# A change to a kernel

A Trainium2 kernel in raw Bass. Each change is traced through the code before it is run; then its result is given, and at the end why.

## The inputs

From the reference program:

~~~python
D_MODEL = 1024
BATCH = 1
SEQ = 1024
DEPTH = 1
GRID_W = 64
CTX_LEN = 256
D_FOURIER = 256
FOURIER_GROUPS = 4
D_CONV = 256
CONV_WIDTH = 31
N_NA_HEADS = 8
NA_HEAD_DIM = 64
D_NA = N_NA_HEADS * NA_HEAD_DIM
WIN_ROWS = 8
WIN_COLS = 16
QKV_START = D_FOURIER + 2 * D_CONV
KV_START = QKV_START + D_NA
D_IN = QKV_START + 3 * D_NA
D_MIX = D_FOURIER + D_CONV + D_NA
D_FF = 4 * D_MODEL
N_MOD = 6
RMS_EPS = 1e-6
LN_EPS = 1e-5
HEAD_DIM = 64
POOL_WIDTH = D_MODEL // 4
POOL_WINDOWS = (2, 4, 8, 16)
POOL_GROUPS = len(POOL_WINDOWS)
POOL_GROUP_DIM = POOL_WIDTH // POOL_GROUPS
ATTN_WIDTH = D_MODEL - POOL_WIDTH
ATTN_HEADS = ATTN_WIDTH // HEAD_DIM
DILATION_CFG = ((128, 1), (512, 4), (2048, 16))
N_DIL = len(DILATION_CFG)
HEADS_PER_DIL = ATTN_HEADS // N_DIL
ATTN_OUT_WIDTH = HEADS_PER_DIL * HEAD_DIM
IN_PROJ_WIDTH = POOL_WIDTH + 3 * ATTN_WIDTH
OUT_PROJ_WIDTH = POOL_WIDTH + ATTN_OUT_WIDTH
ROT_DIM = HEAD_DIM // 4
ROPE_THETA = 500000.0
D_FF_2 = 11 * D_MODEL // 4
def setup_inputs(seed=0):
    out = dict(first_inputs(seed))
    for name, value in second_inputs(seed + 1).items():
        if name != "x":
            out[name + "_2"] = value
    return out
def setup_inputs(seed=0):
    import zlib
    import numpy as np
    out = dict(_drawn_inputs(seed))
    spreads = {}
    factors = {'norm1_g': 2.893,
     'conv_dw_b': 8.0,
     'conv_norm_g': 4.961,
     'conv_norm_b': 23.723,
     'conv_pw_b': 8.0,
     'na_rpb': 8.0,
     'b_pool_2': 5.262,
     'conv_b_2': 8.0}
    for name, (base, spread) in spreads.items():
        noise = np.random.default_rng([zlib.crc32(name.encode()), seed]).standard_normal(out[name].shape)
        drawn = base * np.exp(spread * noise) if base else spread * noise
        out[name] = __import__('jax').numpy.asarray(drawn.astype(out[name].dtype))
    for name, factor in factors.items():
        out[name] = (out[name] * factor).astype(out[name].dtype)
    return out
~~~

## The kernel

This version passes the check below. Parts that the changes do not touch are left out, as marked.

~~~python
import math
from contextlib import ExitStack
import numpy as np
import concourse.bass as bass
from concourse import mybir
F32 = mybir.dt.float32
F32R = mybir.dt.float32r
I32 = mybir.dt.int32
ACT = mybir.ActivationFunctionType
ALU = mybir.AluOpType
AX = mybir.AxisListType
P = 128
SEQ = 1024
D = 1024
KT = D // P
TT = SEQ // P
CTX = 256
CT = CTX // P
HALF = 512
GRID_W = 64
HEADS = 8
PAIRS = HEADS // 2
DH = 64
SCALE = DH ** -0.5
D_FF = 4 * D
# ... lines 26 to 40 left out
GROUPS = 3
GH = 4
HEAD_AT = [0, 2, 1, 3]
D_FF2 = 2816
# ... lines 45 to 50 stand in the diff
        ("conv_norm_b", 2), ("conv_pw_b", 2), ("b_pool_2", 2), ("pool_scale_2", 2),
        ("conv_w_2", 66), ("conv_b_2", 22)]
VROW = {}
# ... lines 54 to 124 left out
def bass_two_blocks(nc, a, out):
    with ExitStack() as ctx:
        base = -(-nc.sbuf_base // 32) * 32
        def at(name, kb, shape, dt=F32):
            return nc.alloc_sbuf_tensor_at("b_" + name, shape, dt, offset=base + int(kb * 1024))
        sems = {}
        def sem(name):
            if name not in sems:
                sems[name] = ctx.enter_context(nc.semaphore("s_" + name))
            return sems[name]
        PS = ctx.enter_context(nc.psum_tensor("ps_all", [P, 8, HALF], F32))
        def bank2(b):
            return PS[:, b:b + 2, :].rearrange("p b n -> p (b n)")
# ... lines 138 to 146 left out
        def vec(name, t=0, n=1):
            return vcol[:, bass.ds(t + VROW[name], n)]
# ... lines 149 to 157 left out
        mod1, modc, mod2 = small(48), small(16), small(48)
# ... lines 159 to 163 left out
        st_m, st_m2, st_neg, st_d, st_d2, st_r = (small(2) for _ in range(6))
# ... lines 165 to 189 left out
        ks = [at(f"ks{s}", 95 + 5 * s, [P, SEQ + CTX]) for s in range(2)]
# ... lines 191 to 197 left out
        ao = at("ao", 163, [P, TT, HEADS * DH])
# ... lines 199 to 203 left out
        hn_l = at("hn_l", 151, [P, KT, SEQ], F32R)
        hid_h = at("hid_h", 39, [P, 2, 2, SEQ], F32R)
        hid_l = at("hid_l", 55, [P, 2, 2, SEQ], F32R)
# ... lines 207 to 216 stand in the diff
        pos = at("pos", 95, [P, SEQ], I32)
        ang = at("ang", 99, [P, SEQ])
        turn = at("turn", 103, [P, SEQ])
        turn_i = at("turn_i", 107, [P, SEQ], I32)
        v2 = at("v2", 95, [P, GROUPS * TT, 256])
# ... lines 222 to 228 left out
        wp = at("wp", 85, [P, 2, P])
        s2 = [at(f"sc2{s}", 15 + 4 * s, [P, GH, 256]) for s in range(2)]
# ... lines 231 to 237 stand in the diff
        cwn = at("cwn", 32, [P, TT, GROUPS, GH])
        cden = at("cden", 15.75, [P, TT, GH])
        csum = at("csum", 16, [P, TT, GH, DH])
        cterm = at("cterm", 24, [P, TT, GH, DH])
# ... lines 242 to 244 left out
        gbuf = at("gbuf", 7, [P, 2, SEQ])
        gelu = at("gelu", 15, [P, 2, SEQ])
# ... lines 247 to 253 stand in the diff
        st_rr = small(4)
        def vpad_edges(side):
            lo = 0 if side == 0 else PADT + SEQ
            return vpad[:, :, lo:lo + PADT]
        o_rows = nc.dram_tensor("o_rows", [GROUPS, SEQ, ROWW], F32, kind="Internal").ap()
# ... lines 259 to 262 left out
        CH1 = D_FF // (2 * P)
        U_WIN2 = U_FF1 + 2 * CH1
# ... lines 265 to 267 left out
        C_FF1, C_FF2 = 0, CH1
# ... lines 269 to 272 left out
        up_evac = sem("up_evac")
# ... lines 274 to 278 left out
        def carry(eng):
            eng.sem_inc(sem("carried"), 1)
        def load_up(sp, u, w, m, slot, raw_n, kt=KT, dn_before=None):
# ... lines 282 to 286 left out
            sp.dma_start(w_raw[:, slot, 0:kt * P].rearrange("p (k f) -> p k f", k=kt),
                         up_src(w, bass.ts(m, P))).then_inc(raw_in[slot], 16)
        def load_dn(sp, d, w, row, slot, u_before):
            sp.wait_ge(up_full, u_before)
            carry(sp)
            sp.dma_start(w_raw[:, slot, :], w[bass.ts(row, P), :]).then_inc(raw_in[slot], 16)
# ... lines 293 to 311 left out
        def mul_up(pe, u, slot, xh, xl, kt=KT, extra=None):
            pe.wait_ge(up_full, u + 3)
            pe.wait_ge(up_evac, u + 1)
# ... lines 315 to 337 left out
        nsem = {s: sem("norm_" + s) for s in ("sq", "sums", "root", "rstd", "diag", "bc", "hn", "mod", "high", "low")}
        def norm_scalar(act, n, src):
            n8, n1 = KT * NORMS[n], NORMS[n]
            for k in range(KT):
                if k >= 2:
                    act.wait_ge(nsem["sums"], n8 + k - 1)
                act.activation(nsq[:, k % 2, :], src[:, k, :], ACT.Square).then_inc(nsem["sq"], 1)
# ... lines 345 to 347 left out
        def norm_tensor(pe, n):
            n8, n1 = KT * NORMS[n], NORMS[n]
            for k in range(KT):
                pe.wait_ge(nsem["sq"], n8 + k + 1)
# ... lines 352 to 360 left out
        def norm_vector(dve, n):
            n8, n1 = KT * NORMS[n], NORMS[n]
            dve.wait_ge(nsem["root"], n1 + 1)
            dve.reciprocal(rstd8, root8).then_inc(nsem["rstd"], 1)
# ... lines 365 to 393 left out
        def _(sp):
# ... lines 395 to 406 left out
            with sp.Fori(0, 4) as i:
                for s in range(2):
                    load_up(sp, i * 2 + K0 + s, w_in, i * 2 + K0 + s, s, None)
                for b in range(2):
                    for k in range(KT):
                        s = k % 2
                        sp.wait_ge(sem("ada1_used"), i * 16 + b * KT + k + 1)
                        sp.dma_start(ada_ring1[:, s, :], a["ada_w"][bass.ts(k, P),
                                     bass.ds(i * 1024 + 2048 + b * 512, 512)]).then_inc(sem(f"ada1_in{s}"), 16)
            sp.dma_start(rpb_rows, bass.AP(a["rpb"].tensor, 0, [[0, GRID_W], [1, RPB_LEN]])).then_inc(sem("rpb_in"), 16)
# ... lines 417 to 425 left out
            for p in range(PAIRS):
# ... lines 427 to 429 left out
                for h in range(2):
                    for par in range(2):
                        off = RPB_PAD + (2 * p + h) * RPB_ROWS * RPB_COLS + (1 - par) * RPB_COLS + RPB_COLS // 2
                        src = bass.AP(rpb_rows.tensor, off, [[RPB_LEN - 1, GRID_W], [RPB_COLS, BIAS_ROWS], [1, GRID_W]])
                        dst = tb[s][par * GRID_W:(par + 1) * GRID_W, h, :].rearrange("p (r c) -> p r c", c=GRID_W)
                        sp.dma_start(dst, src).then_inc(sem(f"bias_in{s}"), 16)
            sp.wait_ge(sem("na_out"), 4)
            for m in range(2):
                sp.dma_start(xslab[:, m, :, :], a["x"].rearrange("(t p) f -> p t f", p=P)[:, :, bass.ts(m, P)]
                             ).then_inc(sem(f"slab_in{m}"), 16)
            with sp.Fori(1, 4) as i:
                for s in range(2):
                    load_up(sp, i * 2 + U_WO1 + s, a["w_out"], i * 2 + s, s, None)
                    sp.wait_ge(sem("slab_used"), i * 2 + s - 1)
                    sp.dma_start(xslab[:, s, :, :], a["x"].rearrange("(t p) f -> p t f", p=P)[:, :, bass.ds((i * 2 + s) * P, P)]
                                 ).then_inc(sem(f"slab_in{s}"), 16)
            def ff1_up(c):
                for s in range(2):
                    load_up(sp, c * 2 + U_FF1 + s, a["mlp_w1"], c * 2 + s, s, None, dn_before=c * 2 + s - 1 + 2 * C_FF1)
            def ff1_dn(c):
# ... lines 450 to 471 stand in the diff
                load_dn(sp, None, a["mlp_w2"], 2 * (CH1 - 1) + s, s, U_FF1 + 2 * CH1 + 2)
            sp.wait_ge(dn_done, 16 * CH1 + 1)
            sp.dma_start(pos[:, :], bass.AP(a["positions_2"].tensor, 0, [[0, P], [1, SEQ]])).then_inc(sem("pos_in"), 16)
            for s in range(2):
                load_up(sp, U_WIN2 + s, a["w_in_2"], s, s, None, dn_before=2 * CH1 + 2)
# ... lines 477 to 483 left out
            sp.wait_ge(sem("v2_turned"), GROUPS * TT // 4)
            sp.dma_start(wp[:, :, :], a["w_pool"].rearrange("c p f -> p c f")).then_inc(sem("point_in"), 16)
            for g in range(GROUPS):
                rows = o_rows[g]
                for b in range(TT):
                    n = g * TT + b
                    sp.wait_ge(sem("o2_ready"), n + 1)
                    if g == 0:
                        dst = rows[b * P:(b + 1) * P]
                    elif g == 1:
# ... lines 494 to 502 stand in the diff
                for s in range(2):
                    load_up(sp, i * 2 + U_WO2 + s, a["w_out_2"], i * 2 + s, s, None, kt=4)
# ... lines 505 to 535 left out
        def _(pool):
            pool.sem_inc(up_full, 2)
            pool.sem_inc(dn_full, 2)
            pool.sem_inc(up_done, 2)
            pool.sem_inc(up_evac, 2)
            pool.sem_inc(dn_evac, 2)
# ... lines 542 to 547 stand in the diff
            pool.sem_inc(sem("probt_set"), 1)
            pool.sem_inc(sem("na_o"), 1)
            pool.memset(ones[:, :], 1.0).then_inc(sem("ones_set"), 1)
# ... lines 551 to 557 left out
            with pool.Fori(0, PAIRS // 2) as i:
                for s in range(2):
                    pool.wait_ge(up_evac, W_IN_TILES + 2)
# ... lines 561 to 563 left out
                    pool.tensor_copy(ks[s][:, 0:SEQ], pt1[:, i * 2 + (K0 + s), :]).then_inc(sem("staged"), 1)
                    pool.tensor_copy(ks[s][:, SEQ:], ckv[:, i * 2 + s, :]).then_inc(sem("staged"), 1)
# ... lines 566 to 570 left out
                    pool.tensor_tensor(tbv, tbv, const("col_mask").unsqueeze(1).to_broadcast([P, 2 * BIAS_ROWS, GRID_W]),
                                       ALU.add).then_inc(sem("bias_set"), 1)
                    pool.wait_ge(sem("bias_set"), i * 10 + 5 * s + 1)
                    carry(pool)
# ... lines 575 to 585 left out
            def ff1_up(c, r):
                for s in range(2):
                    split_up(pool, c * 2 + U_FF1 + s, s, r + 1, r * 2 + s + 1)
            def ff1_dn(c, r):
                for s in range(2):
                    split_dn(pool, None, s, r + 1, r * 2 + s + 1, c * 16)
# ... lines 592 to 626 left out
        def _(act):
# ... lines 628 to 631 left out
            for t in range(TT + CT):
# ... lines 633 to 635 left out
                act.activation(junk[:, t % 2, :], xtok[:, t, :], ACT.Square, accum_out=ss10[:, t:t + 1]).then_inc(sem("ss"), 1)
            act.wait_ge(sem("ss"), TT + CT)
            act.activation(root10, ss10, ACT.Sqrt, scale=1.0 / D, bias=eps_rms).then_inc(sem("root10"), 1)
            act.wait_ge(sem("vec_set"), 1)
            act.activation(silu_c, vec("c", 0, 24), ACT.Silu).then_inc(sem("silu"), 1)
# ... lines 641 to 653 left out
            def out1(u, scale=1.0, ctx_tile=None, slot=0):
                act.wait_ge(up_done, u + 3)
                if ctx_tile is not None:
                    act.activation(ckv[:, ctx_tile, :], PS[:, 4 + slot, 0:CTX], ACT.Copy).then_inc(sem("ckv_set"), 1)
                act.activation(pt1[:, u, :], bank2(2 * slot), ACT.Copy, scale=scale).then_inc(up_evac, 1)
# ... lines 659 to 662 left out
            act.wait_ge(up_evac, Q0 + 2)
# ... lines 664 to 670 left out
            for c in range(2):
                act.wait_ge(sem("four_w"), c + 1)
                act.activation(four_ab[:, c, :], PS[:, 6 + c, :], ACT.Copy).then_inc(sem("four_ab"), 1)
            for t in range(TT):
                act.wait_ge(sem("four_z"), t + 1)
                act.activation(zf[:, t, :], PS[:, 4 + t % 2, :], ACT.Copy).then_inc(sem("zf_set"), 1)
            for c in range(2):
                act.wait_ge(sem("ln_d"), c + 1)
                act.activation(conv_sq[:, c, :], conv_acc[:, c, :], ACT.Square).then_inc(sem("ln_sq"), 1)
            act.wait_ge(sem("ln_sums"), 2)
            act.activation(ln_r[:, :], bank2(2), ACT.Sqrt, scale=1.0 / 256, bias=eps_ln).then_inc(sem("ln_root"), 1)
            for n in range(2):
                act.wait_ge(sem("four_done"), 2 * n + 1)
                act.activation(four_e[n][:, :], PS[:, 6 - 2 * n, :], ACT.Copy).then_inc(sem("four_e"), 1)
                act.activation(four_y[:, n, NYQ:NYQ + 1], PS[:, n, 0:1], ACT.Copy).then_inc(sem("four_e"), 1)
            for c in range(2):
                act.wait_ge(sem("ln_y"), c + 1)
                act.activation(conv_acc[:, c, :], conv_acc[:, c, :], ACT.Silu, scale=vec("conv_norm_g", c),
                               bias=vec("conv_norm_b", c)).then_inc(sem("conv_s"), 1)
# ... lines 690 to 694 left out
            with act.Fori(0, PAIRS // 2) as i:
                for s in range(2):
# ... lines 697 to 702 left out
                    for n in range(17):
                        if n < 16:
                            w = WIN_N[n % 8]
                            act.wait_ge(sem("na_max"), n0 + n + 1)
                            act.activation(prob[n % 2][:, 0:w], sbias[n % 2][:, 0:w], ACT.Exp,
                                           bias=st_neg[:, n % 2:n % 2 + 1], accum_out=st_d[:, n % 2:n % 2 + 1]
                                           ).then_inc(sem("na_exp"), 1)
                            act.activation(prob[n % 2][:, w:w + CTX], bank2(2 * (n % 2))[:, w:w + CTX], ACT.Exp,
                                           bias=st_neg[:, n % 2:n % 2 + 1], accum_out=st_d2[:, n % 2:n % 2 + 1]
                                           ).then_inc(sem("na_exp"), 1)
# ... lines 713 to 731 left out
            act.wait_ge(up_evac, U_FF1 + 2)
            norm_scalar(act, "mlp", xt)
            modulate_scalar(act, "mlp", gs2, mod1[:, 24:32])
            def ff1_square(c, s, hid, wait_free):
# ... lines 736 to 744 stand in the diff
                act.activation(hid_h[:, hid, s, :], sq[:, s, :], ACT.Copy).then_inc(sem("ff1_high"), 1)
            for s in range(2):
                ff1_square(0, s, 0, False)
            with act.Fori(0, (CH1 - 2) // 2) as j:
# ... lines 749 to 751 left out
            for s in range(2):
                ff1_square(CH1 - 1, s, 1, True)
            act.wait_ge(dn_evac, 16 * CH1 + 2)
# ... lines 755 to 757 left out
            modulate_scalar(act, "mix2", gsm, mod2[:, 0:8])
# ... lines 759 to 763 left out
            def out2(u, m, scale, slot):
                act.wait_ge(up_done, u + 3)
                act.activation(pt2[:, m, :], bank2(2 * slot), ACT.Copy, scale=scale).then_inc(up_evac, 1)
# ... lines 767 to 774 left out
            for n in range(GROUPS * TT // 4):
# ... lines 776 to 778 left out
            for c in range(2):
# ... lines 780 to 783 left out
                act.activation(pout[:, :], bank2(2 * c), ACT.Identity, scale=vec("pool_scale_2", c),
# ... lines 785 to 787 left out
            for n in range(GROUPS * TT + 1):
                if n < GROUPS * TT:
                    w = keys2(n)
# ... lines 791 to 797 stand in the diff
                    act.activation(pt2t[(n - 1) % 2][:, 0:w, :], bank2(4)[:, 0:w * P].rearrange("p (k q) -> p k q", q=P),
                                   ACT.Copy).then_inc(sem("pt2_set"), 1)
# ... lines 800 to 804 left out
            with act.Fori(0, KT // 2) as i:
                for s in range(2):
                    act.wait_ge(up_done, i * 2 + (U_WO2 + 3 + s))
                    act.activation(y2[:, i * 2 + s, :], bank2(2 * s), ACT.Copy).then_inc(up_evac, 1)
            act.wait_ge(up_evac, U_FF2 + 2)
# ... lines 810 to 812 left out
            modulate_scalar(act, "ffn2", gsf, mod2[:, 24:32])
            def ff2_tile(c, i, hid, wait_free):
# ... lines 815 to 817 left out
                act.activation(gbuf[:, i, :], bank2(0), ACT.Identity, scale=vec("conv_w_2", f + 44),
                               bias=vec("conv_b_2", f)).then_inc(sem("ff2_gate"), 1)
                act.wait_ge(up_evac, u + 3)
                act.activation(gelu[:, i, :], gbuf[:, i, :], ACT.Gelu_apprx_tanh).then_inc(sem("ff2_gelu"), 1)
                act.wait_ge(up_evac, u + 4)
                if wait_free:
                    act.wait_ge(dn_done, c * 16 - 15 + 16 * C_FF2)
                act.activation(hid_h[:, hid, i, :], gv[:, i, :], ACT.Copy).then_inc(sem("ff2_high"), 1)
# ... lines 826 to 840 left out
        def _(dve):
            steps = 0
            def link(ins):
                nonlocal steps
                steps += 1
                ins.then_inc(sem("step"), 1)
                dve.wait_ge(sem("step"), steps)
            dve.wait_ge(sem("vec_turned"), 1)
            dve.tensor_copy(vcol[:, :], PS[:, 7, 0:VEC_TILES * P]).then_inc(sem("vec_set"), 1)
            dve.wait_ge(sem("silu"), 1)
            for b in range(2):
                for k in range(KT):
                    n = b * KT + k
                    dve.wait_ge(sem(f"ada_in{n % 2}"), 16 * (n // 2 + 1))
                    for v in range(2):
                        acc = ada_acc0[:, 2 * b + v, :]
                        c = silu_c[:, v * KT + k:v * KT + k + 1]
                        if k == 0:
                            ins = dve.tensor_scalar(acc, ada_ring0[:, n % 2, :], c, None, ALU.mult)
                        else:
                            dve.wait_ge(*((sem("ada_acc"), n) if v == 0 else (sem("ada_used"), n + 2)))
                            ins = dve.scalar_tensor_tensor(out=acc, in0=ada_ring0[:, n % 2, :], scalar=c, in1=acc,
                                                           op0=ALU.mult, op1=ALU.add)
                        ins.then_inc(sem("ada_acc") if v == 0 else sem("ada_used"), 1)
                    if n == 3:
                        dve.wait_ge(sem("root10"), 1)
                        dve.reciprocal(rstd10, root10).then_inc(sem("rstd10"), 1)
            dve.wait_ge(sem("ada_sum0"), 2)
            dve.tensor_tensor(mod1[:, 0:16], PS[:, 6, 0:16], vec("ada_b", 0, 16), ALU.add).then_inc(sem("mod1"), 1)
            dve.tensor_tensor(modc, PS[:, 6, 16:32], vec("ada_b", 0, 16), ALU.add).then_inc(sem("mod1"), 1)
# ... lines 871 to 876 left out
            for k in range(KT + 1):
                if k < KT:
                    for lo, hi, g, m in ((0, SEQ, gs1, mod1), (SEQ, SEQ + CTX, gsc, modc)):
                        dve.tensor_scalar(xs[:, k, lo:hi], xs[:, k, lo:hi], g[:, k:k + 1], m[:, k:k + 1], ALU.mult,
                                          ALU.add).then_inc(sem("hn1"), 1)
# ... lines 882 to 893 left out
            def tap(n, first=False):
                for c in range(2):
                    w = vec("conv_dw_w", n * 2 + c)
                    if first:
                        ins = dve.tensor_scalar(conv_acc[:, c, :], vpad[:, c, n:n + SEQ], w, vec("conv_dw_b", c),
                                                ALU.mult, ALU.add)
                    else:
                        dve.wait_ge(sem("taps"), n * 2 + c - 1)
                        ins = dve.scalar_tensor_tensor(out=conv_acc[:, c, :], in0=vpad[:, c, bass.ds(n, SEQ)], scalar=w,
                                                       in1=conv_acc[:, c, :], op0=ALU.mult, op1=ALU.add)
                    ins.then_inc(sem("taps"), 1)
# ... lines 905 to 907 left out
            with dve.Fori(0, 4) as i:
                for b in range(2):
                    for k in range(KT):
# ... lines 911 to 913 left out
                        if k == 0:
                            ins = dve.tensor_scalar(ada_acc1[:, :], ada_ring1[:, 0, :], c, None, ALU.mult)
                        else:
                            dve.wait_ge(sem("ada1_used"), i * 16 + n + 2)
                            ins = dve.scalar_tensor_tensor(out=ada_acc1[:, :], in0=ada_ring1[:, k % 2, :], scalar=c,
                                                           in1=ada_acc1[:, :], op0=ALU.mult, op1=ALU.add)
                        ins.then_inc(sem("ada1_used"), 1)
# ... lines 921 to 924 left out
                    dve.tensor_tensor(mod1[:, bass.ds(lo, 4)], PS[:, 7, 4 * b:4 * b + 4],
                                      vec("ada_b", lo, 4), ALU.add).then_inc(sem("ada1_mod"), 1)
# ... lines 927 to 930 left out
            for c in range(2):
                dve.scalar_tensor_tensor(out=conv_acc[:, c, :], in0=bank2(0), scalar=-1.0 / 256, in1=conv_acc[:, c, :],
                                         op0=ALU.mult, op1=ALU.add).then_inc(sem("ln_d"), 1)
            dve.wait_ge(sem("ln_root"), 1)
            dve.reciprocal(ln_r[:, :], ln_r[:, :]).then_inc(sem("ln_rstd"), 1)
# ... lines 936 to 938 left out
            for n in range(2):
                dve.wait_ge(sem("four_e"), 2 * n + 2)
                dve.wait_ge(sem("four_done"), 2 * n + 2)
                odd = PS[:, 7 - 2 * n, :]
                dve.tensor_tensor(four_y[:, n, 0:NYQ], four_e[n][:, :], odd, ALU.subtract).then_inc(sem("four_mir"), 1)
                dve.tensor_tensor(four_y[:, n, SEQ - 1:NYQ:-1], four_e[n][:, 1:NYQ], odd[:, 1:NYQ], ALU.add
                                  ).then_inc(sem("four_mir"), 1)
            with dve.Fori(0, PAIRS // 2) as i:
                for s in range(2):
                    n0 = i * 32 + 16 * s
                    dve.wait_ge(sem("bias_set"), i * 10 + 5 * s + 5)
                    for n in range(18):
                        if n < 16:
# ... lines 952 to 957 left out
                            if n >= 2:
                                dve.wait_ge(sem("na_exp"), i * 64 + 32 * s + 2 * n - 2)
                            carry(dve)
                            scores = bank2(2 * e)
                            dve.tensor_tensor_reduce(sbias[e][:, 0:w], scores[:, 0:w], bias, 1.0, BIG, ALU.add, ALU.max,
                                                     st_m[:, e:e + 1]).then_inc(sem("na_biased"), 1)
                            dve.tensor_reduce(st_m2[:, e:e + 1], scores[:, w:w + CTX], AX.X, ALU.max).then_inc(sem("na_max2"), 1)
                            dve.wait_ge(sem("na_biased"), n0 + (n + 18))
# ... lines 966 to 976 stand in the diff
                            dve.tensor_scalar(ao[:, t, bass.ds(i * 256 + (128 * s + 64 * h), 64)], PS[:, 6 + n % 2, 0:DH],
                                              st_rr[:, (n - 2) % 4:(n - 2) % 4 + 1], None, ALU.mult).then_inc(sem("na_o"), 1)
            for k in range(KT):
                dve.wait_ge(sem("mix_high"), k + 1)
                src = four_y[:, k, :] if k < 2 else conv_out[:, k - 2, :] if k < 4 else bank2(2 * (k - 4))
                dve.tensor_tensor(mix_l[:, k, :], src, mix_h[:, k, :].bitcast(F32), ALU.subtract).then_inc(sem("mix_low"), 1)
            with dve.Fori(0, KT // 2) as i:
                for s in range(2):
                    dve.wait_ge(up_done, i * 2 + (U_WO1 + 3 + s))
                    dve.wait_ge(sem("xt_set"), i * 2 + s + 1)
                    dve.scalar_tensor_tensor(out=xt[:, i * 2 + s, :], in0=bank2(2 * s), scalar=mod1[:, bass.ds(i * 2 + (16 + s), 1)],
# ... lines 988 to 1007 stand in the diff
                dve.tensor_tensor(hid_l[:, hid, s, :], sq[:, s, :], hid_h[:, hid, s, :].bitcast(F32), ALU.subtract
                                  ).then_inc(sem("ff1_low"), 1)
            def ff1_add(c, lo, hi):
                for n in range(lo, hi):
                    m, j = divmod(n, 2)
                    part = xt[:, m, j * HALF:(j + 1) * HALF]
# ... lines 1014 to 1038 stand in the diff
                                         ).then_inc(sem("gmix"), 1)
            dve.wait_ge(sem("gmix"), 5)
            norm_vector(dve, "final")
            for k in range(KT):
                dve.scalar_tensor_tensor(out=xt[:, k, :], in0=xt[:, k, :], scalar=vec("final_norm_g", k), in1=bank2(0),
# ... lines 1044 to 1047 left out
            for part, shift in (("sin", 0.0), ("cos", 0.25)):
# ... lines 1049 to 1053 left out
                link(dve.tensor_scalar(turn[:, :], ang[:, :], 1.0 / (2 * math.pi), shift, ALU.mult, ALU.add))
                link(dve.tensor_copy(turn_i[:, :], turn[:, :]))
                link(dve.tensor_copy(turn[:, :], turn_i[:, :]))
                for step in two_pi_parts():
                    link(dve.scalar_tensor_tensor(out=ang[:, :], in0=turn[:, :], scalar=-step, in1=ang[:, :], op0=ALU.mult,
                                                  op1=ALU.add))
                if part == "cos":
                    link(dve.tensor_scalar(ang[:, :], ang[:, :], math.pi / 2, None, ALU.add))
                lim = float(np.nextafter(np.float32(math.pi), np.float32(0)))
                dve.tensor_scalar(out_arg[:, :], ang[:, :], lim, -lim, ALU.min, ALU.max).then_inc(sem(part + "_arg"), 1)
            dve.wait_ge(up_evac, U_WIN2 + W_IN2_TILES + 2)
            dve.wait_ge(sem("rot_tab"), 2)
            for m in range(12):
# ... lines 1067 to 1073 left out
                if g == 0:
                    dst = [qk2[:, m, :]]
                    s0, s1 = [rt[m % 2][:, :]], [rt2[m % 2][:, :]]
                elif g == 1:
                    dst = [qk2[:, m, n * HALF:(n + 1) * HALF].rearrange("p (r i) -> p r i", r=4) for n in range(2)]
                    s0, s1 = ([x[:, n * HALF:(n + 1) * HALF].rearrange("p (i r) -> p r i", r=4) for n in range(2)]
                              for x in (rt[m % 2], rt2[m % 2]))
                else:
                    dst = [qk2[:, m, :].rearrange("p (r k) -> p r k", r=8)]
                    s0, s1 = ([x[:, :].rearrange("p (k r) -> p r k", r=8)] for x in (rt[m % 2], rt2[m % 2]))
                for d, x, y in zip(dst, s0, s1):
                    ins = dve.tensor_tensor(d, x, y, ALU.add)
                    ins.then_inc(sem("qk2_set"), 1)
            dve.tensor_tensor(pbias, vec("b_pool_2", 0, 2), vec("pool_scale_2", 0, 2), ALU.mult).then_inc(sem("pool_b"), 1)
            for c in range(2):
# ... lines 1089 to 1091 left out
                for n in range(2 if c == 0 else 4):
                    dst = bufs[n % 2]
                    if c == 0 and n == 1 or c == 1 and n == 3:
                        lo = 64
                        old = bufs[(n - 1) % 2]
                        link(dve.tensor_copy(dst[0:64, :], old[0:64, :]))
                    link(dve.tensor_copy(dst[lo:, 0:lag], src[lo:, 0:lag]))
                    link(dve.tensor_tensor(dst[lo:, lag:], src[lo:, lag:], src[lo:, 0:SEQ - lag], ALU.add))
                    src, lag = dst, 2 * lag
# ... lines 1101 to 1109 left out
            for n in range(GROUPS * TT + 2):
                e = n % 2
                if n < GROUPS * TT:
                    w = keys2(n)
                    mask = const("causal16") if n >= 2 * TT else const("causal")[:, 256 - w:]
# ... lines 1115 to 1133 stand in the diff
            link(dve.tensor_tensor(cmax[:, :, :], mx[0], mx[1], ALU.max))
            link(dve.tensor_tensor(cmax[:, :, :], cmax[:, :, :], mx[2], ALU.max))
            for g in range(2):
# ... lines 1137 to 1140 left out
            for g in range(1, GROUPS):
                link(dve.tensor_tensor(cmax[:, :, :], cw[:, :, g, :], dn[g], ALU.mult))
                link(dve.tensor_tensor(cden[:, :, :], cden[:, :, :], cmax[:, :, :], ALU.add))
            link(dve.reciprocal(cden[:, :, :], cden[:, :, :]))
            for g in range(GROUPS):
# ... lines 1146 to 1148 left out
            for t in range(TT):
                for g in range(GROUPS):
                    src = oall[:, t, g, 0:GH * DH].rearrange("p (h d) -> p h d", d=DH)
                    wt = cwn[:, t, g, :].unsqueeze(2).to_broadcast([P, GH, DH])
                    if g == 0:
                        link(dve.tensor_tensor(csum[:, t, :, :], src, wt, ALU.mult))
                    else:
                        link(dve.tensor_tensor(cterm[:, t, :, :], src, wt, ALU.mult))
                        ins = dve.tensor_tensor(csum[:, t, :, :], csum[:, t, :, :], cterm[:, t, :, :], ALU.add)
                        if g == 2:
                            ins.then_inc(sem("c_sum"), 1)
# ... lines 1160 to 1167 left out
            for k in range(KT):
# ... lines 1169 to 1171 left out
                dve.tensor_tensor(xt[:, k, :], xt[:, k, :], y2[:, k, :], ALU.add).then_inc(sem("x2_ready"), 1)
# ... lines 1173 to 1176 left out
            def ff2_gate(c, i):
# ... lines 1178 to 1180 left out
                dve.scalar_tensor_tensor(out=gbuf[:, i, 1:], in0=bank2(0)[:, 0:SEQ - 1], scalar=vec("conv_w_2", f + 22),
                                         in1=gbuf[:, i, 1:], op0=ALU.mult, op1=ALU.add).then_inc(sem("ff2_tap"), 1)
                dve.wait_ge(sem("ff2_tap"), f + 1)
                dve.scalar_tensor_tensor(out=gbuf[:, i, 2:], in0=bank2(0)[:, 0:SEQ - 2], scalar=vec("conv_w_2", f),
                                         in1=gbuf[:, i, 2:], op0=ALU.mult, op1=ALU.add).then_inc(up_evac, 1)
            def ff2_value(c, i):
# ... lines 1187 to 1189 left out
                dve.tensor_tensor(gv[:, i, :], gelu[:, i, :], bank2(2), ALU.mult).then_inc(up_evac, 1)
# ... lines 1191 to 1194 left out
            def ff2_add(c, lo, hi):
                for n in range(lo, hi):
# ... lines 1197 to 1199 left out
                    dve.tensor_tensor(part, part, PS[:, 4 + n % 2, :], ALU.add).then_inc(dn_evac, 1)
# ... lines 1201 to 1218 left out
            for k in range(KT):
# ... lines 1220 to 1222 left out
                dve.tensor_tensor(xt[:, k, :], xt[:, k, :], y2[:, k, :], ALU.add).then_inc(sem("x3_ready"), 1)
        @block.tensor
        def _(pe):
# ... lines 1226 to 1265 left out
            pe.wait_ge(up_evac, W_IN_TILES + 2)
# ... lines 1267 to 1310 left out
            with pe.Fori(0, PAIRS // 2) as i:
                for s in range(2):
                    n0 = i * 32 + 16 * s
                    def scores(n):
# ... lines 1315 to 1317 left out
                        dst = bank2(2 * (n % 2))
                        q = qs[s][rows, t * P:(t + 1) * P]
                        if n >= 2:
                            pe.wait_ge(sem("na_exp"), n0 * 2 + (2 * n - 2))
# ... lines 1322 to 1326 left out
                    def turned(n):
                        pe.wait_ge(sem("na_exp"), n0 * 2 + (2 * n + 2))
# ... lines 1329 to 1377 left out
            def ff1_up(c):
                for s in range(2):
                    mul_up(pe, c * 2 + (U_FF1 + s), s, hn_h, hn_l)
            def ff1_dn(c, hid):
                pe.wait_ge(sem("ff1_low"), c * 2 + 2)
# ... lines 1383 to 1402 stand in the diff
            pe.wait_ge(nsem["low"], 2 * KT)
            with pe.Fori(0, W_IN2_TILES // 2) as i:
                for s in range(2):
                    mul_up(pe, i * 2 + (U_WIN2 + s), s, hn_h, hn_l)
            pe.wait_ge(up_evac, U_WIN2 + W_IN2_TILES + 2)
            for m in range(12):
                if m >= 2:
                    pe.wait_ge(sem("rot_s"), m - 1)
                for j in range(2):
                    mm = pe.matmul(PS[:, 2 * (m % 2) + j, :], const("rotate"), pt2[:, Q2 + m, j * HALF:(j + 1) * HALF],
# ... lines 1413 to 1425 left out
            for c in range(2):
                pe.wait_ge(sem("pmix"), c + 1)
                for j in range(2):
                    mm = pe.matmul(PS[:, 2 * c + j, :], wp[:, c, :], pmix[:, c, j * HALF:(j + 1) * HALF], start=True, stop=True)
                mm.then_inc(sem("pool_y"), 1)
            pe.wait_ge(sem("qk2_set"), 16)
            pe.wait_ge(sem("v2_set"), GROUPS * TT // 4)
# ... lines 1433 to 1448 left out
            def d_turned(n):
                nk = keys2(n) // P
                pe.wait_ge(sem("d_exp"), GH * (n + 1))
# ... lines 1452 to 1458 left out
            def d_values(n):
# ... lines 1460 to 1462 left out
                if n >= 2:
                    pe.wait_ge(sem("o2_ready"), n - 1)
# ... lines 1465 to 1468 left out
                mm.then_inc(sem("d_pv"), 1)
# ... lines 1470 to 1538 left out
~~~

## The check

Each version is built for the chip and then run in the instruction-level simulator with its race detector on. The run must end, and the outputs must be finite and agree with the reference within bounds. A version can fail by a data race, a semaphore race, a deadlock, NaN or inf, wrong values, a read of memory that it has not written, or a refusal by the build. The simulator fills memory that was never written with NaN and refuses most reads of bytes that still belong to an earlier tile.

## Change 1, to the kernel above

~~~diff
--- before.py
+++ after.py
@@ -45,6 +45,7 @@
 FF2_TILES = D_FF2 // P
 ROT = 16
 THETA = 500000.0
+ADA2 = 6 * D // (D_FF // 256)
 VECS = [("ada_b", 48), ("b_ada_2", 48), ("norm1_g", 8), ("norm2_g", 8), ("final_norm_g", 8),
         ("g_pre_mix_2", 8), ("g_post_mix_2", 8), ("g_pre_ffn_2", 8), ("g_post_ffn_2", 8),
         ("c", 8), ("c_ctx", 8), ("c_2", 8), ("conv_dw_w", 62), ("conv_dw_b", 2), ("conv_norm_g", 2),
@@ -207,10 +208,9 @@
         nsq = at("nsq", 39, [P, 2, SEQ])
         ndiag = at("ndiag", 47, [P, SEQ])
         nhn = at("nhn", 51, [P, 2, SEQ])
-        ada_ring2 = at("ada_ring2", 87, [P, 2, 768])
-        ada_acc2 = at("ada_acc2", 93, [P, 768])
-        relu = at("relu", 96, [P, 2, SEQ])
-        sq = at("sq", 104, [P, 2, SEQ])
+        sq = at("sq", 87, [P, 2, SEQ])
+        ada_in2 = at("ada_in2", 95, [P, KT, ADA2])
+        ada_acc2 = at("ada_acc2", 107, [P, ADA2])
         pt2 = at("pt2", 7, [P, W_IN2_TILES, SEQ])
         cos = at("cos", 87, [P, SEQ])
         sin = at("sin", 91, [P, SEQ])
@@ -231,7 +231,7 @@
         pr2 = [at(f"pr2{s}", 23 + 4 * s, [P, GH, 256]) for s in range(2)]
         pt2t = [at(f"pt2t{s}", 31 + 4 * s, [P, 8, P]) for s in range(2)]
         ROWW = GH * DH + 2 * GH
-        og = [at(f"og{s}", 39 + 1.5 * s, [P, ROWW]) for s in range(2)]
+        og = [at(f"og{s}", 87 + 1.5 * s, [P, ROWW]) for s in range(4)]
         oall = at("oall", 43, [P, TT, GROUPS, ROWW])
         cw = at("cw", 15, [P, TT, GROUPS, GH])
         cmax = at("cmax", 15.5, [P, TT, GH])
@@ -247,7 +247,7 @@
         gv = at("gv", 23, [P, 2, SEQ])
         otok = at("otok", 119, [P, 2, D])
         st2_neg = [small(GH), small(GH)]
-        st2_den = [og[s][:, GH * DH + GH:] for s in range(2)]
+        st2_den = [x[:, GH * DH + GH:] for x in og]
         def keys2(n):
             g, b = divmod(n, TT)
             return 256 if (g == 0 and b) or (g == 1 and b >= 4) else P
@@ -450,22 +450,21 @@
                 for s in range(2):
                     load_dn(sp, None, a["mlp_w2"], c * 2 + s, s, c * 2 + U_FF1 + 2 + 3 + s)
             def ada2_in(b):
-                for k in range(KT):
-                    s = k % 2
-                    sp.wait_ge(sem("ada2_used"), b * KT + k + 1)
-                    sp.dma_start(ada_ring2[:, s, :], a["w_ada_2"][bass.ts(k, P), bass.ds(b * 768, 768)]
-                                 ).then_inc(sem(f"ada2_in{s}"), 16)
+                sp.wait_ge(sem("ada2_used"), b * KT + 2)
+                carry(sp)
+                sp.dma_start(ada_in2[:, :, :], a["w_ada_2"].rearrange("(k p) f -> p k f", p=P)[:, :, bass.ds(b * ADA2, ADA2)]
+                             ).then_inc(sem("ada2_in"), 16)
             for s in range(2):
                 load_up(sp, U_FF1 + s, a["mlp_w1"], s, s, None)
             sp.wait_ge(up_done, U_FF1 + 2)
             ada2_in(0)
             with sp.Fori(0, (CH1 - 2) // 2) as j:
-                ff1_up(j * 2 + 1)
-                ff1_dn(j * 2)
-                ff1_up(j * 2 + 2)
-                ff1_dn(j * 2 + 1)
-                ada2_in(j + 1)
+                for e in range(2):
+                    ff1_up(j * 2 + 1 + e)
+                    ada2_in(j * 2 + 1 + e)
+                    ff1_dn(j * 2 + e)
             ff1_up(CH1 - 1)
+            ada2_in(CH1 - 1)
             ff1_dn(CH1 - 2)
             for s in range(2):
                 sp.wait_ge(dn_full, 2 * (CH1 - 2) + s + 3)
@@ -494,9 +493,9 @@
                         dst = rows.rearrange("(n i r) w -> n r i w", n=2, r=4)[b // 4, b % 4]
                     else:
                         dst = rows.rearrange("(k r) w -> r k w", r=8)[b]
-                    sp.dma_start(dst, og[n % 2][:, :]).then_inc(sem(f"o2_out{n % 2}"), 16)
-            for e in range(2):
-                sp.wait_ge(sem(f"o2_out{e}"), 16 * GROUPS * TT // 2)
+                    sp.dma_start(dst, og[n % 4][:, :]).then_inc(sem(f"o2_out{n % 4}"), 16)
+            for e in range(4):
+                sp.wait_ge(sem(f"o2_out{e}"), 16 * GROUPS * TT // 4)
             for g in range(GROUPS):
                 sp.dma_start(oall[:, :, g, :], o_rows[g].rearrange("(t p) w -> p t w", p=P)).then_inc(sem("oall_in"), 16)
             with sp.Fori(1, KT // 2) as i:
@@ -542,6 +541,7 @@
             pool.sem_inc(sem("ada_used"), 2)
             pool.sem_inc(sem("ada1_used"), 2)
             pool.sem_inc(sem("ada2_used"), 2)
+            pool.sem_inc(sem("mod2"), 1)
             pool.sem_inc(sem("na_biased"), 17)
             pool.sem_inc(dn_done, 1)
             pool.sem_inc(sem("v_turned"), 1)
@@ -736,9 +736,9 @@
                 act.wait_ge(up_done, c * 2 + U_FF1 + s + 3)
                 if wait_free:
                     act.wait_ge(sem("ff1_low"), c * 2 + s - 1)
-                act.activation(relu[:, s, :], bank2(2 * s), ACT.Relu).then_inc(up_evac, 1)
+                act.activation(sq[:, s, :], bank2(2 * s), ACT.Relu).then_inc(up_evac, 1)
                 act.wait_ge(up_evac, c * 2 + U_FF1 + s + 3)
-                act.activation(sq[:, s, :], relu[:, s, :], ACT.Square).then_inc(sem("ff1_sq"), 1)
+                act.activation(sq[:, s, :], sq[:, s, :], ACT.Square).then_inc(sem("ff1_sq"), 1)
                 act.wait_ge(sem("ff1_sq"), c * 2 + s + 1)
                 if wait_free:
                     act.wait_ge(dn_done, c * 16 - 15 + 16 * C_FF1)
@@ -791,7 +791,7 @@
                     act.wait_ge(sem("d_max"), n + 1)
                     for h in range(GH):
                         act.activation(pr2[n % 2][:, h, 0:w], s2[n % 2][:, h, 0:w], ACT.Exp, bias=st2_neg[n % 2][:, h:h + 1],
-                                       accum_out=st2_den[n % 2][:, h:h + 1]).then_inc(sem("d_exp"), 1)
+                                       accum_out=st2_den[n % 4][:, h:h + 1]).then_inc(sem("d_exp"), 1)
                 if n >= 1:
                     w = keys2(n - 1) // P * GH
                     act.wait_ge(sem("d_turned"), n)
@@ -966,11 +966,13 @@
                             dve.wait_ge(sem("na_max2"), n0 + n + 1)
                             dve.tensor_scalar(st_neg[:, e:e + 1], st_m[:, e:e + 1], st_m2[:, e:e + 1], -1.0, ALU.max,
                                               ALU.mult).then_inc(sem("na_max"), 1)
-                            dve.wait_ge(sem("na_exp"), i * 64 + 32 * s + 2 * n + 2)
+                        if 1 <= n <= 16:
+                            e = (n - 1) % 2
+                            dve.wait_ge(sem("na_exp"), i * 64 + (32 * s + 2 * n))
                             dve.tensor_tensor(st_r[:, e:e + 1], st_d[:, e:e + 1], st_d2[:, e:e + 1], ALU.add
                                               ).then_inc(sem("na_den"), 1)
-                            dve.wait_ge(sem("na_den"), i * 64 + 32 * s + 2 * n + 1)
-                            dve.reciprocal(st_rr[:, n % 4:n % 4 + 1], st_r[:, e:e + 1]).then_inc(sem("na_den"), 1)
+                            dve.wait_ge(sem("na_den"), i * 64 + (32 * s + 2 * n - 1))
+                            dve.reciprocal(st_rr[:, (n - 1) % 4:(n - 1) % 4 + 1], st_r[:, e:e + 1]).then_inc(sem("na_den"), 1)
                         if n >= 2:
                             h, t = divmod(n - 2, 8)
                             dve.wait_ge(sem("na_pv"), n0 + n - 1)
@@ -988,20 +990,21 @@
                                              in1=xt[:, i * 2 + s, :], op0=ALU.mult, op1=ALU.add).then_inc(up_evac, 1)
             norm_vector(dve, "mlp")
             modulate_vector(dve, "mlp", xt)
-            def ada2_sum(b, ks):
-                for k in ks:
-                    dve.wait_ge(sem(f"ada2_in{k % 2}"), b * 64 + 16 * (k // 2 + 1))
+            def ada2_sum(b):
+                dve.wait_ge(sem("ada2_in"), b * 16 + 16)
+                for k in range(KT):
                     c = silu_c[:, 16 + k:17 + k]
                     if k == 0:
-                        ins = dve.tensor_scalar(ada_acc2[:, :], ada_ring2[:, 0, :], c, None, ALU.mult)
+                        ins = dve.tensor_scalar(ada_acc2[:, :], ada_in2[:, 0, :], c, None, ALU.mult)
                     else:
-                        dve.wait_ge(sem("ada2_used"), b * 8 + k + 2)
-                        ins = dve.scalar_tensor_tensor(out=ada_acc2[:, :], in0=ada_ring2[:, k % 2, :], scalar=c,
+                        dve.wait_ge(sem("ada2_used"), b * KT + (k + 2))
+                        ins = dve.scalar_tensor_tensor(out=ada_acc2[:, :], in0=ada_in2[:, k, :], scalar=c,
                                                        in1=ada_acc2[:, :], op0=ALU.mult, op1=ALU.add)
                     ins.then_inc(sem("ada2_used"), 1)
             def ada2_mod(b):
                 dve.wait_ge(sem("ada2_sum"), b + 1)
-                dve.tensor_tensor(mod2[:, bass.ds(b * 6, 6)], PS[:, 6, 0:6], vec("b_ada_2", b * 6, 6), ALU.add
+                n = ADA2 // P
+                dve.tensor_tensor(mod2[:, bass.ds(b * n, n)], PS[:, 6, 0:n], vec("b_ada_2", b * n, n), ALU.add
                                   ).then_inc(sem("mod2"), 1)
             def ff1_lowhalf(c, s, hid):
                 dve.wait_ge(sem("ff1_high"), c * 2 + s + 1)
@@ -1014,25 +1017,22 @@
                     dve.wait_ge(dn_done, c * 16 + (16 * C_FF1 + n + 2))
                     dve.scalar_tensor_tensor(out=part, in0=PS[:, 4 + n % 2, :], scalar=mod1[:, 40 + m:41 + m], in1=part,
                                              op0=ALU.mult, op1=ALU.add).then_inc(dn_evac, 1)
-            ada2_sum(0, range(KT))
+            def ff1_step(c, prev, hid):
+                ff1_lowhalf(c, 0, hid)
+                ff1_lowhalf(c, 1, hid)
+                ada2_mod(prev)
+                ff1_add(prev, 0, 16)
+                ada2_sum(c)
+            ada2_sum(0)
             for s in range(2):
                 ff1_lowhalf(0, s, 0)
-            ada2_mod(0)
             with dve.Fori(0, (CH1 - 2) // 2) as j:
                 for e in range(2):
-                    c = j * 2 + 1 + e
-                    ada2_sum(j + 1, range(4 * e, 4 * e + 4))
-                    ff1_lowhalf(c, 0, 1 - e)
-                    ff1_add(j * 2 + e, 0, 4)
-                    ff1_lowhalf(c, 1, 1 - e)
-                    ff1_add(j * 2 + e, 4, 16)
-                ada2_mod(j + 1)
-            ff1_lowhalf(CH1 - 1, 0, 1)
-            ff1_add(CH1 - 2, 0, 4)
-            ff1_lowhalf(CH1 - 1, 1, 1)
-            ff1_add(CH1 - 2, 4, 16)
+                    ff1_step(j * 2 + 1 + e, j * 2 + e, 1 - e)
+            ff1_step(CH1 - 1, CH1 - 2, 1)
+            ada2_mod(CH1 - 1)
             ff1_add(CH1 - 1, 0, 16)
-            dve.wait_ge(sem("mod2"), 8)
+            dve.wait_ge(sem("mod2"), CH1 + 1)
             for g, w, c, op in ((gsm, "g_pre_mix_2", 8, ALU.add), (ggm, "g_post_mix_2", 16, ALU.mult),
                                 (gsf, "g_pre_ffn_2", 32, ALU.add), (ggf, "g_post_ffn_2", 40, ALU.mult)):
                 dve.scalar_tensor_tensor(out=g, in0=mod2[:, c:c + 8], scalar=1.0, in1=vec(w, 0, 8), op0=op, op1=ALU.mult
@@ -1115,19 +1115,19 @@
                     dve.wait_ge(sem("d_scored"), n + 1)
                     if n >= 2:
                         dve.wait_ge(sem("d_exp"), 4 * n - 4)
-                        dve.wait_ge(sem(f"o2_out{e}"), 16 * (n // 2))
+                    if n >= 4:
+                        dve.wait_ge(sem(f"o2_out{n % 4}"), 16 * (n // 4))
                     sc = bank2(2 * e).rearrange("p (h k) -> p h k", h=GH)[:, :, 0:w]
                     dve.tensor_tensor(s2[e][:, :, 0:w], sc, mask.unsqueeze(1).to_broadcast([P, GH, w]), ALU.add
                                       ).then_inc(sem("d_masked"), 1)
                     dve.wait_ge(sem("d_masked"), n + 1)
-                    dve.tensor_reduce(og[e][:, GH * DH:GH * DH + GH], s2[e][:, :, 0:w], AX.X, ALU.max).then_inc(sem("d_mx"), 1)
+                    dve.tensor_reduce(og[n % 4][:, GH * DH:GH * DH + GH], s2[e][:, :, 0:w], AX.X, ALU.max).then_inc(sem("d_mx"), 1)
                     dve.wait_ge(sem("d_mx"), n + 1)
-                    dve.tensor_scalar(st2_neg[e], og[e][:, GH * DH:GH * DH + GH], -1.0, None, ALU.mult).then_inc(sem("d_max"), 1)
-                if n >= 2 or n == 1:
-                    j = n - 1
-                    if j < GROUPS * TT:
-                        dve.wait_ge(sem("d_pv"), j + 1)
-                        dve.tensor_copy(og[j % 2][:, 0:GH * DH], PS[:, 6 + j % 2, 0:GH * DH]).then_inc(sem("o2_ready"), 1)
+                    dve.tensor_scalar(st2_neg[e], og[n % 4][:, GH * DH:GH * DH + GH], -1.0, None, ALU.mult).then_inc(sem("d_max"), 1)
+                if n >= 2:
+                    j = n - 2
+                    dve.wait_ge(sem("d_pv"), j + 1)
+                    dve.tensor_copy(og[j % 4][:, 0:GH * DH], PS[:, 6 + j % 2, 0:GH * DH]).then_inc(sem("o2_ready"), 1)
             dve.wait_ge(sem("oall_in"), 16 * GROUPS)
             mx = [oall[:, :, g, GH * DH:GH * DH + GH] for g in range(GROUPS)]
             dn = [oall[:, :, g, GH * DH + GH:] for g in range(GROUPS)]
@@ -1383,20 +1383,20 @@
                 mul_dn(pe, c * 2 + 2 * C_FF1, hid, c * 16 + 16 * C_FF1)
             def ada2_reduce(b):
                 pe.wait_ge(sem("ada2_used"), b * KT + (2 + KT))
-                pe.wait_ge(sem("mod2"), b)
-                for f in range(6):
+                pe.wait_ge(sem("mod2"), b + 1)
+                for f in range(ADA2 // P):
                     mm = pe.matmul(PS[:, 6, f:f + 1], ada_acc2[:, f * P:(f + 1) * P], ones[:, 0:1], start=True, stop=True)
                 mm.then_inc(sem("ada2_sum"), 1)
             ff1_up(0)
-            ada2_reduce(0)
             with pe.Fori(0, (CH1 - 2) // 2) as j:
-                ff1_up(j * 2 + 1)
-                ff1_dn(j * 2, 0)
-                ff1_up(j * 2 + 2)
-                ff1_dn(j * 2 + 1, 1)
-                ada2_reduce(j + 1)
+                for e in range(2):
+                    ff1_up(j * 2 + 1 + e)
+                    ada2_reduce(j * 2 + e)
+                    ff1_dn(j * 2 + e, e)
             ff1_up(CH1 - 1)
+            ada2_reduce(CH1 - 2)
             ff1_dn(CH1 - 2, 0)
+            ada2_reduce(CH1 - 1)
             ff1_dn(CH1 - 1, 1)
             norm_tensor(pe, "final")
             norm_tensor(pe, "mix2")
~~~

### Trace

1. Hunks in order.
- `ADA2 = 6*1024 // 16 = 384`; `CH1 = 16`; 16 × 384 = 6144.
- Layout: `relu` and `ada_ring2` go; `sq` 87–95 KiB, `ada_in2` 95–107, `ada_acc2` 107–108.5.
- `og`: four slots from 87 KiB, 1056 bytes each, pitch 1.5 KiB; `st2_den` follows.
- SP: `ada2_in` is one DMA per chunk on `ada2_in`, 16 chunks, waiting `ada2_used`; `o2_out0..3`.
- Pool: `mod2` starts at 1.
- ACT: Relu and Square in place on `sq`; `accum_out` into `st2_den[n % 4]`.
- DVE: the `na_den` block moves one trip later; `ada2_sum`, `ada2_mod`, `ff1_step` rewritten; the `og` copy moves to `j = n - 2`.
- PE: `ada2_reduce` per chunk, PSUM bank 6 columns 0:3, `mod2` wait `b + 1`.

2. Space. The old region ended at 104 + 8 = 112 KiB; the new one ends at 108.5. `ada_in2` is 8 × 384 × 4 = 12288 bytes, exactly 95–107. The DMA source has contiguous 1536-byte runs, 128 partitions outermost, no cast, so SP may issue it.

3. `ada_in2` load against its readers. `ada2_used` starts at 2 and only DVE adds, 8 per chunk. `ada2_in(b)` waits `b*8 + 2`: b=1 waits 10, reached when all of `ada2_sum(0)` is complete; b=15 waits 122. The next DMA is therefore issued only after DVE passed `ada2_in >= 16b + 16`, so one DMA is in flight on that semaphore at a time. Inside the sum, k=1 waits `8b + 3`, the k=0 result. For b=0 the load follows `sp.wait_ge(up_done, U_FF1 + 2)`, completion of the last `w_out` tile on PE; the attention-era tenants near 95–105 (`ks`) were read by PE before that. Other tenants of 87–112 are in lines left out; the old layout put a DMA at 87 and ACT writes at 96–112, the new one a DMA at 95–107, gated by that wait.

4. Is `ada_acc2` overwritten while PE reads it? `ada2_reduce(b)` waits `ada2_used >= 8b + 10`, the end of sum b. In `ff1_step(c, prev)`, `ada2_mod(prev)` waits `ada2_sum >= prev + 1` before `ada2_sum(c)` writes at k=0 with prev = c − 1. The Trainium skill, TensorE page, says matmuls finish in program order, so the increment on the third matmul covers all three. The same-engine write over sum c−1 is covered through PE, which waited for that sum. Closed by the wait in `ada2_mod`.

5. Bank 6 and `mod2`. With the preset 1, reduce(b) waits `mod2 >= b + 1`: b=0 passes at once, b=1 needs `ada2_mod(0)` complete, b=15 needs 16, after `ada2_mod(14)`. PE and DVE alternate on bank 6. The final `dve.wait_ge(sem("mod2"), CH1 + 1)` is 17 = 1 + 16. Columns: b=15 writes `mod2[:, 45:48]` of 48, reads rows 45..47 of 48 in `b_ada_2`. The Pool increment is at kernel start; a DVE increment needs reduce(0), which waits `mod2 >= 1`, so the order of increments is fixed.

6. Deadlock in the MLP loop. PE order: up0, up1, reduce0, dn0, up2, reduce1, dn1, …, up15, reduce14, dn14, reduce15, dn15. DVE: sum0, low0, then low(c), mod(c−1), add(c−1), sum(c). SP: up(c), ada_in(c), dn(c−1).
- c=1: SP `ada2_in(1)` needs sum0, done early; dn-load 0 follows. ACT square(1) waits `dn_done >= 1` (preset) and `ff1_low`; low(1), mod0 (reduce0 needs only sum0), add0, sum1 proceed.
- c=2: `ada2_in(2)` needs sum1, after add0, which needs PE dn0, whose load precedes it in SP order. ACT square(2) needs `dn_done >= 17`, dn0. reduce1 needs sum1 and mod0, both done. dn1 needs its load, after `ada2_in(2)`, which is satisfied, and `dn_evac` from add1, reached after low(2) and mod1.
- End: `ada2_in(15)` needs sum14 (after add13). reduce15 follows dn14 and needs sum15, after add14, which needs only dn14. mod15 precedes add15, and dn15 follows reduce15. No cycle appears.

7. In-place `sq`. Relu(c, s) writes `sq[:, s]`, last read by `ff1_lowhalf(c−1, s)` and ACT's Copy. With `wait_free` it waits `ff1_low >= 2c + s − 1`; low(c−1, s) is increment 2(c−1) + s + 1, the same number. That DVE op itself waited `ff1_high`, covering the Copy. Square waits `up_evac` for the Relu; input and output are the identical pattern. `ff1_square(0, s, 0, False)` follows the "mlp" norm, after `up_evac >= U_FF1 + 2`.

8. Moved `na_den` block. Item m = n − 1 is handled in trip n: `na_exp >= base + 2n = 2m + 2`, `na_den >= 2n − 1 = 2m + 1`, equal to the old counts; n=16 finishes m=15, giving 32 increments per s. Does exp(m+2) overwrite `st_d[e]` before the add(m) reads it? Add(m) is in trip m+1, followed by the `na_den` wait for its completion; `na_max(m+2)` is issued in trip m+2, and exp(m+2) waits on it. Closed. `st_r[e]`: add(m+2) against reciprocal(m); the intervening wait in trip m+2, `na_den >= 2(m+1) + 1`, exceeds 2m + 2. `st_rr[(n−2)%4]` is read in trip n; it was written by reciprocal(n−2), count 2n − 2, and trip n waits 2n − 1 for n ≤ 16. At n=17 it reads slot 3, written by reciprocal(15) in trip 16, count 32; no printed wait in trip 17 asks for `na_den >= 32`. The printed wait is `na_pv >= n0 + 16`, and one DVE op (the n=16 `ao` write) lies between.

9. Following n=17. Does `na_pv` cover reciprocal(15)? PV(15) descends from exp(15), the transposes and ACT's copies; reciprocal(15) also descends from exp(15) but on a side branch. In the old code, reciprocal(15) in trip 15 was read in trip 17 with trips 16 and 17 running no `na_den` wait either, since that block sat under `n < 16`; slot 2 (m=14) was covered by the wait 31 in trip 15, slot 3 by no printed DVE wait. This agrees with a passing run only if the `na_pv` chain covers `na_den` in the left-out lines 713–731 or 1329–1377, or the detector accepts the gap. If PV(m) waits on `na_den`, no cycle arises: reciprocal(m) is in trip m+1, before the `na_pv` wait for m in trip m+2. On the chip, the Trainium skill, VectorE page, says one intervening DVE op removes the stale read; that op is present. The deciding lines are left out.

10. `og` ring. Slots end at 87 + 4.5 KiB + 1056 bytes, below `v2` at 95. They overlap `cos`/`sin` (87–95), last read by DVE's rotation; PE's scores wait `qk2_set >= 16`, and DVE's first `og` write waits `d_scored`. `wp` at 85 is 1 KiB, ending at 86. Reuse: trip n≥4 waits `o2_out{n%4} >= 16*(n//4)`: n=4 needs DMA 0, released by copy j=0 in trip 2; n=23 needs 80, DMA 19. ACT's accumulator write waits `d_max`, after that wait. Copy j waits `d_pv`, downstream of `d_exp`, so all three parts of the slot are written before `o2_ready`. j runs 0..23 over n = 2..25; final waits 96 each. `d_values(n)` waits `o2_ready >= n − 1`, copy n−2 in trip n, which needs `d_scored >= n + 1`; scores(n) must precede values(n) anyway. ACT's exp(n) needs only the first half of trip n.

11. Weighing. The ada ring, bank 6, `sq` and `og` close on printed waits, and no cycle was found. The riskiest new access is the single `ada_in2` reload, closed by `sp.wait_ge(sem("ada2_used"), b * KT + 2)`; the open point is the n=17 read of `st_rr`, whose printed ordering is no weaker than before. The forecast is a pass.

Verdict before the run: it passes the check (chance of passing: 66 in 100).

### Result

The version failed with a data race.

~~~text
RaceCondition: Single-core race (core 0)
READ(b_small1_53) without proper synchronization with prior op WRITE(b_small1_53) which is DVE instruction #320, but this READ is only synchronized with DVE instructions through #319.
Prior Instruction I-3938 : DVE Reciprocal wait:S[s_na_den]>=R[DVE_tmp_3935] out=[dt.float32@b_small1_53_set+7:[[200, 128], [1, 1]]] in=[dt.float32@b_small0_52_set+251:[[256, 128], [1, 1]]]  update:S[s_na_den]++1
Current Instruction I-3954 : DVE TensorScalarPtr out=[dt.float32@b_ao_100_set:R[DVE_tmp_3952][[4096, 128], [1, 64]]] in=[dt.float32@ps_all_set+3584:[[4096, 128], [1, 64]], dt.float32@b_small1_53_set+7:[[200, 128], [1, 1]]] op0=AluOpType.mult reverse0=False op1=AluOpType.bypass reverse1=False apply_transpose=False is_tensor_scalar_addr=False is_scalar_tensor_tensor=False is_tensor_tensor_scan=False negate_second_output=False  update:S[s_na_o]++1
~~~

## Trying a fix

Steps 8 and 9 found this open point. The WRITE is the `Reciprocal` filling `b_small1_53` column +7, `st_rr` slot 3; the READ is trip 17's `ao` product from bank 7. DVE is known complete only through #319, the add; #320 needs `na_den` at 32 within each `s`.

~~~diff
--- before.py
+++ after.py
@@ -977,4 +977,5 @@
                             h, t = divmod(n - 2, 8)
                             dve.wait_ge(sem("na_pv"), n0 + n - 1)
+                            dve.wait_ge(sem("na_den"), i * 64 + (32 * s + 2 * n - 2))
                             dve.tensor_scalar(ao[:, t, bass.ds(i * 256 + (128 * s + 64 * h), 64)], PS[:, 6 + n % 2, 0:DH],
                                               st_rr[:, (n - 2) % 4:(n - 2) % 4 + 1], None, ALU.mult).then_inc(sem("na_o"), 1)
~~~

Reciprocal m gives count 2m + 2, so the reader of m = n - 2 waits 2n - 2: 32 at n = 17, and already met for n up to 16 by the wait for 2n - 1. All these increments precede the wait in DVE order, so no deadlock arises, and the extra reciprocal increment is ordered after the counted ones. The remaining risk is a second race in the later MLP or dilated-attention parts, which this failure kept from running. Chance of passing: 77 in 100.

The patched version passed the check.

The run confirms that the added wait removes the race and that no later fault shows; the patched version was not run on a chip. The patch cures the fault: at `n` = 17 it asks for the last reciprocal's count. For `n` from 2 to 16 the wait is already met by the one for `2 * n - 1`, so a wait under `n == 17` alone would serve. No part of the change is given up.

## Why change 1 failed

The deciding rule behind the message: a DVE read of what an earlier DVE instruction wrote needs a semaphore chain from the DVE write, or from a later DVE compute instruction, or an explicit drain between the two.

In the earlier kernel the reciprocal of item 15 stood in trip 15, before item 13's `ao` write (`na_o`), the last reader of bank 7. PE's reuse of that bank likely waits on it (lines left out), so `na_pv` covered the reciprocal. After the change it is issued behind that write, and the chain misses it.

The Trainium skill's VectorE page treats a same-engine read-after-write as needing a semaphore, but in its measured cases (a `tensor_reduce` statistic as the next op's scalar among them) one intervening DVE op also removed the stale read. Trip 16's `ao` write is such an op, so likely only the checker objects (not run on a chip).

The trace in hindsight. Step 8 found the gap, and steps 9 and 11 let it go, step 11 on the false claim that the "printed ordering is no weaker than before". Step 9 assumed that whatever covered slot 3 in the passing code still did, and considered only an `na_pv` chain through a wait on `na_den`, or a detector that accepts the gap. It never compared the write's position in DVE order, which the change moves past item 13's `na_o` increment. Step 9 also leaned on the intervening op, a chip measurement that gives the detector no ordering. The counts of step 8 hold on recount, and the patched version needed nothing beyond the wait that step 8 had found absent.

To carry over. When a producer in an unrolled DVE pipeline moves a trip later, check the tail trips that skip its block: the last item's read needs a wait that covers the write (one reaching the final count, one on a later DVE compute instruction's increment, or a chain through another engine), or an explicit drain. A cover that ran through another engine holds only if the moved write still precedes the instruction that engine waits on.
